# A change to a kernel

A Trainium2 kernel in Tile. Each change is traced through the code before it is run; then its result is given, and at the end why.

## The inputs

From the reference program:

~~~python
D_MODEL = 1024
BATCH = 1
SEQ = 512
DEPTH = 2
CHUNK = 64
N_MIXERS = 2
N_LAYERS_A = (DEPTH + N_MIXERS - 1) // N_MIXERS
N_LAYERS_B = DEPTH // N_MIXERS
CONV_A_WIDTH = 31
CONV_B_WIDTH = 3
N_GROUPS = 4
EXPERTS_PER_GROUP = 8
N_EXPERTS = N_GROUPS * EXPERTS_PER_GROUP
TOP_K = 2
D_EXPERT = D_MODEL // 2
ROUTE_BLOCK = 128
ALPHA = (2.0 * DEPTH) ** 0.25
BETA = (8.0 * DEPTH) ** -0.25
LN_EPS = 1e-5
kernel_name = "hybrid_conv_hmoe_deepnorm_adaln"
_drawn_inputs = setup_inputs
def setup_inputs(seed: int = 0) -> dict:
    key = jax.random.key(seed)
    ks = jax.random.split(key, 26)
    D, F = D_MODEL, D_EXPERT
    nrm = lambda k, shape, s: jax.random.normal(k, shape, jnp.float32) * s
    return {
        "x": nrm(ks[0], (BATCH, SEQ, D), 1.0),
        "c": nrm(ks[1], (BATCH, D), 1.0),
        "ada_w": nrm(ks[2], (DEPTH, D, 6 * D), 0.5 * D ** -0.5),
        "ada_b": nrm(ks[3], (DEPTH, 6 * D), 0.01),
        "a_w_in": nrm(ks[4], (N_LAYERS_A, D, 2 * D), D ** -0.5),
        "a_b_in": nrm(ks[5], (N_LAYERS_A, 2 * D), 0.01),
        "a_w_dw": nrm(ks[6], (N_LAYERS_A, CONV_A_WIDTH, D), CONV_A_WIDTH ** -0.5),
        "a_b_dw": nrm(ks[7], (N_LAYERS_A, D), 0.01),
        "a_ln_g": 1.0 + nrm(ks[8], (N_LAYERS_A, D), 0.01),
        "a_ln_b": nrm(ks[9], (N_LAYERS_A, D), 0.01),
        "a_w_out": nrm(ks[10], (N_LAYERS_A, D, D), BETA * D ** -0.5),
        "a_b_out": nrm(ks[11], (N_LAYERS_A, D), 0.01),
        "b_w_in": nrm(ks[12], (N_LAYERS_B, D, 3 * D), D ** -0.5),
        "b_w_dw": nrm(ks[13], (N_LAYERS_B, CONV_B_WIDTH, D), CONV_B_WIDTH ** -0.5),
        "b_w_out": nrm(ks[14], (N_LAYERS_B, D, D), BETA * D ** -0.5),
        "mix_ln_g": 1.0 + nrm(ks[15], (DEPTH, D), 0.01),
        "mix_ln_b": nrm(ks[16], (DEPTH, D), 0.01),
        "ffn_ln_g": 1.0 + nrm(ks[17], (DEPTH, D), 0.01),
        "ffn_ln_b": nrm(ks[18], (DEPTH, D), 0.01),
        "r_w_group": nrm(ks[19], (DEPTH, D, N_GROUPS), D ** -0.5),
        "r_b_group": nrm(ks[20], (DEPTH, N_GROUPS), 0.01),
        "r_w_expert": nrm(ks[21], (DEPTH, D, N_EXPERTS), D ** -0.5),
        "r_b_expert": nrm(ks[22], (DEPTH, N_EXPERTS), 0.01),
        "e_w_gate": nrm(ks[23], (DEPTH, N_EXPERTS, D, F), D ** -0.5),
        "e_w_up": nrm(ks[24], (DEPTH, N_EXPERTS, D, F), D ** -0.5),
        "e_w_down": nrm(ks[25], (DEPTH, N_EXPERTS, F, D), BETA * F ** -0.5),
    }
def setup_inputs(seed=0):
    import zlib
    import numpy as np
    out = dict(_drawn_inputs(seed))
    spreads = {}
    factors = {'a_b_in': 7.358,
     'a_b_dw': 4.652,
     'a_ln_g': 5.368,
     'a_ln_b': 7.573,
     'a_b_out': 3.825,
     'mix_ln_b': 2.744,
     'ffn_ln_g': 2.949,
     'ffn_ln_b': 8.099,
     'r_b_group': 4.645,
     'r_b_expert': 6.759}
    for name, (base, spread) in spreads.items():
        noise = np.random.default_rng([zlib.crc32(name.encode()), seed]).standard_normal(out[name].shape)
        drawn = base * np.exp(spread * noise) if base else spread * noise
        out[name] = __import__('jax').numpy.asarray(drawn.astype(out[name].dtype))
    for name, factor in factors.items():
        out[name] = (out[name] * factor).astype(out[name].dtype)
    return out
~~~

## The kernel

This version passes the check below.

~~~python
from collections import deque
from contextlib import ExitStack
import concourse.bass as bass
import concourse.tile as tile
from concourse import mybir
from concourse._compat import with_exitstack
F32 = mybir.dt.float32
F32R = mybir.dt.float32r
BF = mybir.dt.bfloat16
I32 = mybir.dt.int32
AF = mybir.ActivationFunctionType
OP = mybir.AluOpType
AX = mybir.AxisListType
ET = mybir.EngineType
D = 1024
SEQ = 512
KD = 8
NQ = 4
DEPTH = 2
NE = 32
NG = 4
CAP = 64
TAPS = 31
ALPHA = (2.0 * DEPTH) ** 0.25
EPS = 1e-5
RING = 6
NW2 = 21
LAST = 3
BIG = 1e30
FAR = 4096.0
PASSES = ((2, 2), (1, 1, 1, 1), (4,), (2, 2), (4,), (2, 2), (3, 1), (2, 2), (2, 2), (4,), (2, 2), (4,), (2, 2),
          (3, 1), (2, 2), (1, 1, 1, 1))
NP = len(PASSES)
SLOTS = [n for p in PASSES for n in p]
FIRST = [sum(len(p) for p in PASSES[:g]) for g in range(NP)]
RANKS = [-2, -1] + [0] * (NE - 2)
for _r, _p in enumerate(sorted(range(2, NE), key=lambda p: (-SLOTS[p], p))):
    RANKS[_p] = _r
TAPS_PE = (0, 0, 0, 0, 0, 0, 2, 11)
TAPS_G = (11, 11, 11, 11, 9, 9, 9, 7)
@with_exitstack
def trunk_kernel(ctx: ExitStack, tc: tile.TileContext, x, c, ada_w, ada_b, a_w_in, a_b_in, a_w_dw, a_b_dw,
                 a_ln_g, a_ln_b, a_w_out, a_b_out, b_w_in, b_w_dw, b_w_out, mix_ln_g, mix_ln_b, ffn_ln_g,
                 ffn_ln_b, r_w_group, r_b_group, r_w_expert, r_b_expert, e_w_gate, e_w_up, e_w_down, out,
                 dbg=None, stop=None):
    nc = tc.nc
    sb = ctx.enter_context(tc.tile_pool(name="sb", bufs=1))
    pp = ctx.enter_context(tc.tile_pool(name="pp", bufs=1, space=bass.MemoryType.PSUM))
    ctx.enter_context(tc.manual_schedule())
    V, S, G, PE = nc.vector, nc.scalar, nc.gpsimd, nc.tensor
    def T(shape, dt, tag, bufs=1):
        return sb.tile(shape, dt, name=tag, tag=tag, bufs=bufs)
    def W(shape, dt=F32):
        return sb.tile(shape, dt, name="w2", tag="w2", bufs=NW2)
    def M(shape, dt=F32):
        return sb.tile(shape, dt, name="w4", tag="w4", bufs=4)
    PB = {"a": 4, "b": 2, "c": 2}
    def P(tag, shape=(128, 512)):
        return pp.tile(list(shape), F32, name="p" + tag, tag=tag, bufs=PB[tag])
    def bc(ap, shape):
        return ap.to_broadcast(shape)
    todo, have = deque(), deque()
    state = {"out": 0}
    ids = {}
    def pump(n=RING):
        while todo and state["out"] < n:
            have.append(todo.popleft()())
            state["out"] += 1
    def unit():
        return have.popleft()
    def done(n=1):
        state["out"] -= n
        pump()
    def R(shape):
        return sb.tile(shape, F32, name="ring", tag="ring", bufs=RING)
    def u_ada(i, r, kp):
        def f():
            t = R([128, 2, 2048])
            w = ada_w[i, kp * 256:(kp + 1) * 256, r * 2048:(r + 1) * 2048].rearrange("(k p) n -> p k n", p=128)
            for z in (slice(0, 1), slice(1, 2)) if (i, r, kp) == (0, 0, 3) else (slice(0, 2),):
                nc.sync.dma_start(t[:, z], w[:, z])
            return t
        return f
    def u_ain(q):
        def f():
            t = R([128, KD, 2, 256])
            for h in (1, 0):
                nc.sync.dma_start(t[:, :, h, :], a_w_in[0, :, h * D + q * 256:h * D + q * 256 + 256]
                                  .rearrange("(k p) n -> p k n", p=128))
            return t
        return f
    def u_bin(nb):
        def f():
            t = R([128, 3, KD, 128])
            for z, part in enumerate((1, 2, 0)):
                nc.sync.dma_start(t[:, z], b_w_in[0, :, part * D + nb * 128:part * D + nb * 128 + 128]
                                  .rearrange("(k p) n -> p k n", p=128))
            return t
        return f
    def u_out(w, h):
        def f():
            t = R([128, 4, D])
            nc.sync.dma_start(t, w[h * 512:(h + 1) * 512, :].rearrange("(k p) n -> p k n", p=128))
            return t
        return f
    def experts(i, g):
        if g == 0:
            return [slice(0, 1), slice(1, 2)]
        if (i, g) not in ids:
            ids[i, g] = [bass.ds(nc.values_load(ids[i][:1, p:p + 1], engines=[ET.SP], min_val=0, max_val=NE - 1), 1)
                         for p in range(FIRST[g], FIRST[g] + len(PASSES[g]))]
        return ids[i, g]
    def u_gu(i, g, u):
        def f():
            n = 4 // len(PASSES[g])
            t = R([128, 4 // n, n, 2, 512])
            for s, e in enumerate(experts(i, g)):
                for z, w in enumerate((e_w_gate, e_w_up)):
                    nc.sync.dma_start(t[:, s, :, z, :], w[i, e, u * n * 128:(u + 1) * n * 128, :]
                                      .rearrange("o (k p) n -> p (o k) n", p=128))
            return t
        return f
    def u_dn(i, g, u):
        def f():
            n = 4 // len(PASSES[g])
            t = R([128, 4 // n, n, D])
            for s, e in enumerate(experts(i, g)):
                nc.sync.dma_start(t[:, s], e_w_down[i, e, u * n * 128:(u + 1) * n * 128, :]
                                  .rearrange("o (k p) n -> p (o k) n", p=128))
            return t
        return f
    def q_ada(i, r):
        return [u_ada(i, r, kp) for kp in range(4)]
    todo += q_ada(0, 0) + [u_ain(0)] + q_ada(0, 1) + [u_ain(1)] + q_ada(0, 2) + [u_ain(2), u_ain(3)]
    for i in range(DEPTH):
        if i == 1:
            todo += q_ada(1, 2) + [u_bin(nb) for nb in range(KD)]
        else:
            todo.append(u_ada(1, 0, 0))
        todo += [u_out((a_w_out, b_w_out)[i][0], h) for h in range(2)]
        if i == 0:
            todo += q_ada(1, 0)[1:] + q_ada(1, 1)
        for g in range(NP):
            n = len(PASSES[g])
            todo += [u_gu(i, g, u) for u in range(2 * n)] + [u_dn(i, g, u) for u in range(n)]
    rows = [W([128, 128]) for _ in range(5)]
    RC = {}
    def prow(E, t, r, ap):
        n = ap.shape[0]
        E.dma_start(rows[t][r:r + n, :], ap)
        return r + n
    r = prow(nc.sync, 0, 0, c.rearrange("o (r p) -> (o r) p", p=128))
    prow(nc.sync, 0, r, ada_b.rearrange("l (r p) -> (l r) p", p=128))
    X = T([128, NQ, D], F32, "X")
    nc.sync.dma_start(X, x[0].rearrange("(q p) d -> p q d", p=128))
    pump(1)
    r = 0
    for name, ap in (("b_in", a_b_in), ("b_dw", a_b_dw), ("ln_g", a_ln_g), ("ln_b", a_ln_b), ("b_out", a_b_out),
                     ("mg", mix_ln_g), ("mb", mix_ln_b), ("fg", ffn_ln_g), ("fb", ffn_ln_b)):
        RC[name] = r
        r = prow(nc.sync, 1, r, ap.rearrange("l (r p) -> (l r) p", p=128))
        if name == "b_out":
            pump(2)
    n1 = r
    prow(nc.sync, 2, 0, a_w_dw[0, :16].rearrange("k (r p) -> (k r) p", p=128))
    prow(nc.sync, 3, 0, a_w_dw[0, 16:].rearrange("k (r p) -> (k r) p", p=128))
    prow(nc.sync, 4, 0, b_w_dw[0].rearrange("k (r p) -> (k r) p", p=128))
    pump()
    def half(q, h):
        return X[:, q, h * 512:(h + 1) * 512]
    def load_router(i):
        t = W([128, KD, NG + NE])
        S.dma_start(t[:, :, :NG], r_w_group[i].rearrange("(k p) n -> p k n", p=128))
        S.dma_start(t[:, :, NG:], r_w_expert[i].rearrange("(k p) n -> p k n", p=128))
        return t
    IOTA = dict(allow_small_or_imprecise_dtypes=True)
    jp = W([128, 128], I32)
    G.iota(jp, pattern=[[1, 128]], base=0, channel_multiplier=-1)
    ident = T([128, 128], F32, "ident")
    V.tensor_scalar(ident, jp, 0.0, None, op0=OP.is_equal)
    before = T([128, 128], BF, "before")
    V.tensor_scalar(before, jp, 0.0, None, op0=OP.is_gt)
    ones_b = T([128, 128], BF, "ones_b")
    V.memset(ones_b, 1.0)
    mw = W([128, 128])
    V.memset(mw, 1.0 / D)
    epst = T([128, 1], F32, "epst")
    V.memset(epst, EPS)
    U = T([128, KD * SEQ], F32, "RC")
    ut = [U[:, (nb % 4) * 544:(nb % 4) * 544 + TAPS - 1 + SEQ] for nb in range(KD)]
    for nb in range(4):
        G.memset(ut[nb][:, :TAPS - 1], 0.0)
    slot = T([128, 128], F32, "slot")
    G.iota(slot, pattern=[[1, 128]], base=0, channel_multiplier=0, **IOTA)
    rev = T([128, NE], F32, "rev")
    G.iota(rev, pattern=[[-1, NE]], base=NE, channel_multiplier=0, **IOTA)
    lim = T([1, 8], F32, "lim")
    G.iota(lim, pattern=[[CAP, 8]], base=0, channel_multiplier=0, **IOTA)
    ecol = T([NE, 4], F32, "ecol")
    G.iota(ecol[:, 0:1], pattern=[[0, 1]], base=0, channel_multiplier=1, **IOTA)
    V.tensor_scalar(ecol[:, 1:2], ecol[:, 0:1], -1.0, float(NE), op0=OP.mult, op1=OP.add)
    V.tensor_scalar(ecol[:, 2:3], ecol[:, 0:1], 2.0, None, op0=OP.is_ge)
    V.tensor_scalar(ecol[:, 3:4], ecol[:, 0:1], 2.0, 0.0, op0=OP.subtract, op1=OP.min)
    rank = T([NE, NE], BF, "rank")
    cap = T([1, NE], BF, "cap")
    for p in range(NE):
        G.memset(rank[:, p:p + 1], float(RANKS[p]))
        G.memset(cap[:, p:p + 1], 32.0 * SLOTS[p])
    side = {}
    for kind in set(PASSES):
        if len(kind) > 1:
            t = side[kind] = T([128, len(kind)], F32, "side%d" % (len(side),))
            V.memset(t, 0.0)
            o = 0
            for s, n in enumerate(kind):
                for _ in range(n):
                    V.memset(t[o:o + 32, s:s + 1], 1.0)
                    o += 32
    rb = T([128, DEPTH, NG + NE], F32, "rb")
    for i in range(DEPTH):
        G.dma_start(rb[:, i, :NG], bc(r_b_group[i:i + 1, :], [128, NG]))
        G.dma_start(rb[:, i, NG:], bc(r_b_expert[i:i + 1, :], [128, NE]))
    colA = T([128, 104], F32, "colA")
    colP = T([128, n1], F32, "colP")
    dwc = W([128, TAPS * 8])
    dwb = T([128, 24], F32, "dwb")
    def columns(t, n, dst):
        p = P("b")
        PE.transpose(p[:, :n], rows[t][:n, :], ident[:n, :n])
        V.tensor_copy(dst, p[:, :n])
    def pcol(name, j, n=1):
        return colP[:, RC[name] + j:RC[name] + j + n]
    columns(0, 104, colA)
    cact = T([128, KD], F32, "cact")
    S.activation(cact, colA[:, :KD], AF.Silu)
    cw = W([128, KD, 32])
    V.tensor_copy(cw, bc(cact[:, :, None], [128, KD, 32]))
    mods = [T([128, 48], F32, f"mods{i}") for i in range(DEPTH)]
    class Ada:
        def __init__(self, i, r, tag):
            self.i, self.r, self.tag, self.k, self.p = i, r, tag, 0, None
        def step(self, n=1):
            for _ in range(n):
                if self.p is None:
                    self.p = P(self.tag)
                w = unit()
                for kk in range(2):
                    for j in range(4):
                        PE.matmul(self.p[32 * j:32 * j + 32, :], cw[:, self.k, :], w[:, kk, j * 512:(j + 1) * 512],
                                  start=self.k == 0, stop=self.k == KD - 1)
                    self.k += 1
                done()
            return self
        def copy(self):
            self.s = W([128, 512])
            S.activation(self.s, self.p, AF.Copy)
            return self
        def finish(self):
            i, r, s = self.i, self.r, self.s
            q = P(self.tag)
            for b in range(4):
                PE.transpose(q[:, b * 128:(b + 1) * 128], s[:, b * 128:(b + 1) * 128], ident)
            o = r * 16
            V.tensor_add(mods[i][:, o:o + 16].rearrange("p (j b) -> p b j", b=4),
                         q.rearrange("p (b j r) -> p b j r", b=4, r=32)[:, :, :, 0],
                         colA[:, 8 + i * 48 + o:8 + i * 48 + o + 16].rearrange("p (j b) -> p b j", b=4))
            for v in (1, 2, 4, 5):
                if v // 2 == r:
                    V.tensor_scalar(mod(i, v), mod(i, v), 1.0, None, op0=OP.add)
    def mod(i, v):
        return mods[i][:, v * 8:v * 8 + 8]
    def affine(g, b, sc, sh):
        a = T([128, KD], F32, "affA", 2)
        o = T([128, KD], F32, "affB", 2)
        V.tensor_mul(a, g, sc)
        V.tensor_mul(o, b, sc)
        V.tensor_add(o, o, sh)
        return a, o
    def row(cols, scale=1.0, tag="b"):
        res = []
        for h in range(2):
            p = P(tag)
            for b in range(4):
                PE.transpose(p[:, b * 128:(b + 1) * 128], bc(cols[:, h * 4 + b:h * 4 + b + 1], [128, 128]), ident)
            res.append(W([128, 512]))
            S.activation(res[h], p, AF.Copy, scale=scale)
        return res
    def split(hi, lo, x, E=None):
        S.activation(hi, x, AF.Copy)
        (E or V).tensor_sub(lo, x, hi.bitcast(F32))
    def mm3(p, ah, al, bh, bl, start, stop):
        PE.matmul(p, ah, bh, start=start, stop=False)
        PE.matmul(p, ah, bl, start=False, stop=False)
        PE.matmul(p, al, bh, start=False, stop=stop)
    def stats(q):
        st = T([128, 2, 6], F32, "bst", 2)
        for h in range(2):
            V.bn_stats(st[:, h, :], half(q, h))
        mv = T([128, 4], F32, "mv", 2)
        V.bn_aggr(mv[:, 0:2], st)
        S.activation(mv[:, 2:3], mv[:, 1:2], AF.Sqrt, bias=epst, scale=1.0)
        V.reciprocal(mv[:, 2:3], mv[:, 2:3])
        V.tensor_scalar(mv[:, 3:4], mv[:, 0:1], mv[:, 2:3], -1.0, op0=OP.mult, op1=OP.mult)
        return mv
    def ln(q):
        mv = stats(q)
        for h in range(2):
            S.activation(half(q, h), half(q, h), AF.Identity, bias=mv[:, 3:4], scale=mv[:, 2:3])
    def to_channels(q, a, o):
        res = []
        for h in range(2):
            p = P("b", (128, 4, 128))
            t = W([128, 4, 128])
            for b in range(4):
                k = h * 4 + b
                PE.transpose(p[:, b, :], X[:, q, k * 128:(k + 1) * 128], ident)
            for b in range(4):
                k = h * 4 + b
                if b % 2:
                    S.activation(t[:, b, :], p[:, b, :], AF.Identity, bias=o[:, k:k + 1], scale=a[:, k:k + 1])
                else:
                    V.tensor_scalar(t[:, b, :], p[:, b, :], a[:, k:k + 1], o[:, k:k + 1], op0=OP.mult, op1=OP.add)
            res.append(t)
        return res
    def scale_rows(q, a, o):
        for h in range(2):
            G.tensor_mul(half(q, h), half(q, h), a[h])
            G.tensor_add(half(q, h), half(q, h), o[h])
    class Out:
        def __init__(self, grow):
            self.w, self.grow, self.ws, self.ready = [unit(), unit()], grow, {}, -1
        def fold(self, k):
            self.ws[k] = []
            for h in range(2):
                z = self.w[k // 4][:, k % 4, h * 512:(h + 1) * 512]
                G.tensor_mul(z, z, self.grow[h])
                hi = W([128, 512], F32R)
                S.activation(hi, z, AF.Copy)
                self.ws[k].append((hi, W([128, 512], F32R), z))
        def low(self, k):
            self.ready = k
            for hi, lo, z in self.ws[k]:
                V.tensor_sub(lo, z, hi.bitcast(F32))
            if k % 4 == 3:
                done()
        def run(self, uT, pre, uh, ul, rnd, flex, turn, logits):
            def u(k):
                pre(k)
                S.activation(uh[:, k, :], uT[k // 2][:, k % 2, :], AF.Copy)
            def u_low(k):
                V.tensor_sub(ul[:, k, :], uT[k // 2][:, k % 2, :], uh[:, k, :].bitcast(F32))
            def prod(k, q):
                qs = slice(q * 128, (q + 1) * 128)
                for h in range(2):
                    mm3(acc[q, h], uh[:, k, qs], ul[:, k, qs], *self.ws[k][h][:2], start=k == 0, stop=k == KD - 1)
            u(0)
            u_low(0)
            if rnd:
                self.low(0)
                self.fold(1)
            u(1)
            if rnd:
                rnd.copy().finish()
            acc = {(q, h): P("bcaa"[q]) for q in range(NQ) for h in range(2)}
            for k in range(KD):
                if k + 2 < KD:
                    self.fold(k + 2)
                    u(k + 2)
                if k + 1 < KD:
                    u_low(k + 1)
                    if k + 1 > self.ready:
                        self.low(k + 1)
                if k < KD - LAST:
                    for q in range(NQ):
                        prod(k, q)
            for q in range(NQ):
                if q == 3:
                    turn(0)
                for k in range(KD - LAST, KD):
                    prod(k, q)
                for h in range(2):
                    V.scalar_tensor_tensor(half(q, h), half(q, h), ALPHA, acc[q, h], op0=OP.mult, op1=OP.add)
                ln(q)
            for q in range(NQ):
                logits(q)
                if q < NQ - 1:
                    turn(q + 1)
                    if flex and q < 2:
                        flex.step()
    xT = [M([128, 2, SEQ]) for _ in range(4)]
    for k in range(KD):
        p = P("a")
        for q in range(NQ):
            PE.transpose(p[:, q * 128:(q + 1) * 128], X[:, q, k * 128:(k + 1) * 128], ident)
        if k % 2:
            S.activation(xT[k // 2][:, k % 2, :], p, AF.Copy)
        else:
            V.tensor_copy(xT[k // 2][:, k % 2, :], p)
    first = Ada(0, 0, "b").step(3)
    for t, n, dst in ((1, n1, colP), (2, 128, dwc[:, :128]), (3, 120, dwc[:, 128:]), (4, 24, dwb)):
        columns(t, n, dst)
    first.step().copy().finish()
    hT = T([128, KD, SEQ], F32, "RB")
    for k in range(KD):
        V.tensor_scalar(hT[:, k, :], xT[k // 2][:, k % 2, :], mod(0, 1)[:, k:k + 1], mod(0, 0)[:, k:k + 1],
                        op0=OP.mult, op1=OP.add)
    uT = [M([128, 2, SEQ]) for _ in range(4)]
    vt = [uT[k // 2][:, k % 2, :] for k in range(KD)]
    pm = P("c")
    def conv(nb):
        u = ut[nb]
        def src(j):
            return u[:, j:j + SEQ], dwc[:, j * 8 + nb:j * 8 + nb + 1]
        ne, ng = TAPS_PE[nb], TAPS_G[nb]
        vp = W([128, 512])
        for j in range(ng):
            a, wj = src(j)
            z = W([128, 512]) if j else vp
            S.activation(z, a, AF.Copy, scale=wj)
            if j:
                G.tensor_add(vp, vp, z)
        if ne:
            pe = P("a")
            for j in range(ne):
                PE.matmul(pe, diag[nb][j // 4][:, j % 4, :], src(ng + j)[0], start=j == 0, stop=j == ne - 1)
        acc = [P("b"), P("b")]
        for n, j in enumerate(range(ng + ne, TAPS)):
            a, wj = src(j)
            if n < 2:
                V.tensor_scalar(acc[n], a, wj, 0.0 if n else pcol("b_dw", nb), op0=OP.mult, op1=OP.add)
            else:
                V.scalar_tensor_tensor(acc[n % 2], a, wj, acc[n % 2], op0=OP.mult, op1=OP.add)
        if ne:
            V.tensor_add(vp, vp, acc[1])
            V.tensor_add(vt[nb], vp, acc[0])
            V.tensor_add(vt[nb], vt[nb], pe)
        else:
            V.tensor_add(vp, vp, acc[0])
            V.tensor_add(vt[nb], vp, acc[1])
    diag = {}
    def build_diag(nb):
        diag[nb] = [W([128, 4, 128]) for _ in range(0, TAPS_PE[nb], 4)]
        for j in range(TAPS_PE[nb]):
            t = TAPS_G[nb] + j
            S.activation(diag[nb][j // 4][:, j % 4, :], ident, AF.Copy, scale=dwc[:, t * 8 + nb:t * 8 + nb + 1])
    def conv_mean(nb):
        PE.matmul(pm, mw, vt[nb], start=nb == 0, stop=nb == KD - 1)
    rounds = {1: Ada(0, 1, "c"), 3: Ada(0, 2, "c")}
    w = None
    for nb in range(KD):
        if nb % 2 == 0:
            w = unit()
        s = slice((nb % 2) * 128, (nb % 2) * 128 + 128)
        pg, pa = P("a"), P("a")
        for p, h in ((pg, 1), (pa, 0)):
            for k in range(KD):
                PE.matmul(p, w[:, k, h, s], hT[:, k, :], start=k == 0, stop=k == KD - 1)
            if h and nb - 1 in rounds:
                rounds[nb - 1].finish()
        sg = W([128, 512])
        S.activation(sg, pg, AF.Sigmoid, bias=pcol("b_in", 8 + nb), scale=1.0)
        V.scalar_tensor_tensor(ut[nb][:, TAPS - 1:], pa, pcol("b_in", nb), sg, op0=OP.add, op1=OP.mult)
        if nb % 2 == 1:
            done()
        if nb >= 2:
            conv_mean(nb - 2)
        if nb == 5:
            build_diag(6)
            build_diag(7)
        conv(nb)
        if nb in rounds:
            rounds[nb].step(4).copy()
        if nb == 6:
            rnd = Ada(1, 0, "c").step()
        if nb == 3:
            grow = row(mod(0, 2), tag="a")
            gbc = T([128, KD], F32, "cact")
            V.scalar_tensor_tensor(gbc, pcol("b_out", 0, 8), 1.0 / ALPHA, mod(0, 2), op0=OP.mult, op1=OP.mult)
        if nb == 4:
            gb = row(gbc, tag="a")
        if nb >= 4:
            for h in range(2):
                G.tensor_add(half(nb - 4, h), half(nb - 4, h), gb[h])
    aff, off = affine(pcol("mg", 0, 8), pcol("mb", 0, 8), mod(0, 4), mod(0, 3))
    res = Out(grow)
    rw = load_router(0)
    res.fold(0)
    conv_mean(KD - 2)
    conv_mean(KD - 1)
    pv = P("a", (128, 128))
    pick = W([128, NQ, 128])
    G.memset(pick, 0.0)
    for q in range(NQ):
        G.memset(pick[32 * q:32 * q + 1, q, :], 1.0)
    for k in range(KD):
        V.tensor_sub(vt[k], vt[k], pm)
        sq = W([128, 512])
        S.activation(sq, vt[k], AF.Square)
        for q in range(NQ):
            PE.matmul(pv[32 * q:32 * q + 32, :], mw[:, 32 * q:32 * q + 32], sq[:, q * 128:(q + 1) * 128],
                      start=k == 0, stop=k == KD - 1)
    rs = W([128, 128])
    S.activation(rs, pv, AF.Sqrt, bias=epst, scale=1.0)
    V.reciprocal(rs, rs)
    pr = P("a")
    for q in range(NQ):
        PE.matmul(pr[:, q * 128:(q + 1) * 128], pick[:, q, :], rs, start=True, stop=True)
    rsb = W([128, 512])
    S.activation(rsb, pr, AF.Copy)
    rnd.step(3)
    def conv_norm(k):
        V.tensor_mul(vt[k], vt[k], rsb)
        S.activation(vt[k], vt[k], AF.Silu, bias=pcol("ln_b", k), scale=pcol("ln_g", k))
    pre = conv_norm
    for i in range(DEPTH):
        if i:
            aff, off = affine(pcol("mg", i * 8, 8), pcol("mb", i * 8, 8), mod(i, 4), mod(i, 3))
            rw = load_router(i)
        L = W([128, NQ, NG + NE])
        O = T([128, NQ, NE], BF, "r_O")
        r4 = T([128, 7, NQ], F32, "r_4")
        gm, m1, m2, gw, w1, rest, kk = [r4[:, n, :] for n in range(7)]
        nh, nl = T([128, KD, SEQ], F32R, "RB"), T([128, KD, SEQ], F32R, "RC")
        flex = Ada(1, 1, "a") if i == 0 else None
        def b4(ap, n):
            return bc(ap[:, :, None], [128, NQ, n])
        hr = {}
        def turn(q):
            hr[q] = to_channels(q, aff, off)
        def logits(q):
            p = P("c")
            for k in range(KD):
                PE.matmul(p[:, :NG + NE], hr[q][k // 4][:, k % 4, :], rw[:, k, :], start=k == 0, stop=k == KD - 1)
            V.tensor_add(L[:, q, :], p[:, :NG + NE], rb[:, i, :])
            qs = slice(q * 128, (q + 1) * 128)
            split(nh[:, :, qs], nl[:, :, qs], X[:, q, :].rearrange("p (k n) -> p k n", n=128), G)
        res.run(uT, pre, nh, nl, None if i else rnd, flex, turn, logits)
        o1, o2 = W([128, NQ, NE]), W([128, NQ, NE])
        def first_max(dst, m, src, n):
            V.tensor_reduce(m, src, axis=AX.X, op=OP.max)
            V.tensor_tensor(dst, src, b4(m, n), op=OP.is_equal)
            V.tensor_mul(dst, dst, bc(rev[:, None, NE - n:], [128, NQ, n]))
            V.tensor_reduce(kk, dst, axis=AX.X, op=OP.max)
            V.tensor_tensor(dst, dst, b4(kk, n), op=OP.is_equal)
        Lg, Le = L[:, :, :NG], L[:, :, NG:]
        Leg = Le.rearrange("p q (g e) -> p q g e", g=NG)
        go = T([128, NQ, NG], F32, "r_go")
        first_max(go, gm, Lg, NG)
        V.tensor_scalar(go, go, -1.0, BIG, op0=OP.add, op1=OP.mult)
        V.tensor_add(Leg, Leg, bc(go[:, :, :, None], [128, NQ, NG, NE // NG]))
        first_max(o1, m1, Le, NE)
        V.scalar_tensor_tensor(Le, o1, -BIG, Le, op0=OP.mult, op1=OP.add)
        first_max(o2, m2, Le, NE)
        V.tensor_add(O, o1, o2)
        arow = row(pcol("mg", i * 8, 8), ALPHA)
        brow = row(pcol("mb", i * 8, 8), ALPHA)
        GF = row(mod(i, 5))
        if flex:
            flex.step()
        cnt = P("b")
        for q in range(NQ):
            PE.matmul(cnt[:, :NE], ones_b, O[:, q, :], start=q == 0, stop=q == NQ - 1)
        cntc = P("b")
        for q in range(NQ):
            PE.matmul(cntc[:NE, :1], O[:, q, :], ones_b[:, :1], start=q == 0, stop=q == NQ - 1)
        pos = P("a", (128, NQ, 128))
        for q in range(NQ):
            for j in range(q):
                PE.matmul(pos[:, q, :NE], ones_b, O[:, j, :], start=j == 0, stop=False)
            PE.matmul(pos[:, q, :NE], before, O[:, q, :], start=q == 0, stop=True)
        if flex:
            flex.step().copy()
        rk = W([NE, 3, NE])
        kc = T([NE, 2], F32, "r_kc")
        V.memset(rk[:, 1, :], 1.0)
        V.scalar_tensor_tensor(rk[:, 0, :], cnt[:NE, :NE], 2.0 * NE, rev[:NE, :], op0=OP.mult, op1=OP.add)
        V.scalar_tensor_tensor(kc[:, 1:2], cntc[:NE, :1], 2.0 * NE, ecol[:, 1:2], op0=OP.mult, op1=OP.add)
        S.activation(kc[:, 0:1], cntc[:NE, :1], AF.Copy)
        VW = W([128, 2, NQ, NE])
        V.scalar_tensor_tensor(VW[:, 0], pos[:, :, :NE], FAR, O, op0=OP.add, op1=OP.mult)
        V.tensor_scalar(VW[:, 0], VW[:, 0], -FAR, None, op0=OP.add)
        V.scalar_tensor_tensor(rk[:, 2, 2:], rk[:, 0, 2:], kc[:, 1:2], rk[:, 1, 2:], op0=OP.is_gt, op1=OP.mult,
                               accum_out=kc[:, 1:2])
        V.tensor_scalar(kc[:, 1:2], kc[:, 1:2], ecol[:, 2:3], ecol[:, 3:4], op0=OP.mult, op1=OP.add)
        perm = rk[:, 0, :]
        V.tensor_scalar(perm, rank, kc[:, 1:2], None, op0=OP.is_equal)
        def by_place(z, tag):
            p = P("a")
            for q in range(NQ):
                PE.transpose(p[:NE, q * 128:(q + 1) * 128], VW[:, z, q, :], ident)
            t = W([NE, 512])
            S.activation(t, p[:NE, :], AF.Copy)
            p = P("a", (128, NQ, 128))
            for q in range(NQ):
                PE.matmul(p[:, q, :NE], t[:, q * 128:(q + 1) * 128], perm, start=True, stop=True)
            d = T([128, NQ, NE], F32, tag)
            V.tensor_copy(d, p[:, :, :NE])
            return d
        Vd = by_place(0, "Vd")
        pid = P("a")
        PE.matmul(pid[:1, :NE], ecol[:, 0:1], perm, start=True, stop=True)
        PE.matmul(pid[:1, NE:2 * NE], kc[:, 0:1], perm, start=True, stop=True)
        def hits(dst, e):
            V.tensor_tensor(dst, bc(slot[:, None, :dst.shape[2]], dst.shape), bc(e[:, :, None], dst.shape),
                            op=OP.is_equal)
        def onehot(Q):
            t = [W([128, 2, 256], F32R) for _ in range(2)]
            for h in range(2):
                o = 0
                for g in (2 * Q, 2 * Q + 1):
                    s = 0
                    while s < len(PASSES[g]):
                        n = PASSES[g].count(PASSES[g][s])
                        c = 32 * PASSES[g][s]
                        e = FIRST[g] + s
                        sh = [128, 2, n, c]
                        V.tensor_tensor(t[h][:, :, o:o + n * c].rearrange("p q (n c) -> p q n c", c=c),
                                        bc(slot[:, None, None, :c], sh), bc(Vd[:, 2 * h:2 * h + 2, e:e + n, None], sh),
                                        op=OP.is_equal)
                        s += n
                        o += n * c
            return t
        def gather(oh, dst, k0):
            p = P("c", (128, 2, 256))
            for k in (k0, k0 + 1):
                for q in range(NQ):
                    for z, src in enumerate((nh, nl)):
                        PE.matmul(p[:, k - k0], src[:, k, q * 128:(q + 1) * 128], oh[q // 2][:, q % 2, :],
                                  start=q == 0 and z == 0, stop=q == NQ - 1 and z == 1)
            k = k0
            S.activation(dst[k // 4][:, k % 4], p[:, 0], AF.Identity, bias=off[:, k:k + 1], scale=aff[:, k:k + 1])
            k = k0 + 1
            V.tensor_scalar(dst[k // 4][:, k % 4], p[:, 1], aff[:, k:k + 1], off[:, k:k + 1], op0=OP.mult, op1=OP.add)
        ohs = [onehot(0)]
        ids[i] = T([1, NE], I32, "ids")
        V.tensor_copy(ids[i], pid[:1, :NE])
        nbf = W([1, 2, NE, 8])
        V.tensor_tensor(nbf[:, 0], bc(lim[:, None, :], [1, NE, 8]), bc(cap[:, :, None], [1, NE, 8]), op=OP.add)
        V.tensor_tensor(nbf[:, 1], bc(pid[:1, NE:2 * NE, None], [1, NE, 8]), nbf[:, 0], op=OP.is_gt)
        xes = [[M([128, 4, 256]) for _ in range(2)]]
        for k in range(0, KD, 2):
            gather(ohs[0], xes[0], k)
        if flex:
            flex.finish()
        def weights_by_place():
            ge = T([128, NQ, NG], F32, "r_ge")
            V.tensor_sub(ge, Lg, b4(gm, NG))
            S.activation(ge, ge, AF.Exp)
            V.tensor_sub(m2, m2, m1)
            S.activation(m2, m2, AF.Exp)
            V.tensor_reduce(gw, ge, axis=AX.X, op=OP.add)
            V.reciprocal(gw, gw)
            V.tensor_scalar(w1, m2, 1.0, None, op0=OP.add)
            V.reciprocal(w1, w1)
            V.tensor_mul(w1, w1, gw)
            V.tensor_mul(m2, m2, w1)
            V.tensor_mul(o1, o1, b4(w1, NE))
            V.tensor_mul(o2, o2, b4(m2, NE))
            V.tensor_add(VW[:, 1], o1, o2)
            d = by_place(1, "Wd")
            nbs = W([1, NE + 1])
            V.tensor_reduce(nbs[:, :NE], nbf[:, 1], axis=AX.X, op=OP.add)
            V.tensor_reduce(nbs[:, NE:], nbs[:, :NE], axis=AX.X, op=OP.max)
            V.tensor_copy(nbi, nbs)
            ohs.append(onehot(1))
            return d
        nbi = T([1, NE + 1], I32, "nbi")
        for q in range(NQ):
            scale_rows(q, arow, brow)
        if dbg is not None and stop == f"mix{i}":
            nc.sync.dma_start(dbg.rearrange("(q p) d -> p q d", p=128), X)
            return
        def cmat(ohq, C=None):
            p = P("c")
            for q in range(NQ):
                PE.transpose(p[:, q * 128:(q + 1) * 128], ohq(q), ident)
            if C is None:
                C = W([128, 512], F32R)
            S.activation(C, p, AF.Copy)
            return C
        def slot_weights(ohq, e, kind):
            n = len(kind)
            p = P("c")
            for q in range(NQ):
                PE.matmul(p[:, :n], ohq(q), Wd[:, q, e:e + n], start=q == 0, stop=q == NQ - 1)
            w = T([128, 5], F32, "ws", 4)
            if n == 1:
                V.tensor_copy(w[:, 4:5], p[:, :1])
            else:
                V.scalar_tensor_tensor(w[:, :n], p[:, :n], 1.0, side[kind], op0=OP.mult, op1=OP.mult,
                                       accum_out=w[:, 4:5])
            return w[:, 4:5]
        def finish_rows(q):
            for h in range(2):
                V.tensor_mul(half(q, h), half(q, h), arow[h])
                G.tensor_add(half(q, h), half(q, h), brow[h])
            nc.sync.dma_start(out[0, q * 128:(q + 1) * 128, :], X[:, q, :])
        def add_out(q, d, p):
            V.tensor_add(half(q, d), half(q, d), p)
        def combine(pend, j):
            if pend is not None:
                C, ys = pend
                q, d = divmod(j, 2)
                p = P("b")
                for z in range(2):
                    PE.matmul(p, C[:, q * 128:(q + 1) * 128], ys[d][z], start=z == 0, stop=z == 1)
                add_out(q, d, p)
        def block(e, rest, eid, tiles):
            (C, yh, yl, oh), (xa, xb), ox, wt = tiles
            t = oh.rearrange("p (q c) -> p q c", q=NQ)
            for s in range(2):
                hits(t[:, :, s * CAP:(s + 1) * CAP], rest)
            w = slot_weights(lambda q: t[:, q, :].bitcast(F32), e, (4,))
            cmat(lambda q: t[:, q, :].bitcast(F32), C)
            for h, xt in enumerate((xa, xb)):
                p = P("c")
                for q in range(NQ):
                    for z, src in enumerate((nh, nl)):
                        PE.matmul(p.rearrange("p (k n) -> p k n", n=128), t[:, q, :],
                                  src[:, 4 * h:4 * h + 4, q * 128:(q + 1) * 128], start=q == 0 and z == 0,
                                  stop=q == NQ - 1 and z == 1)
                S.activation(xt, p, AF.Copy)
                p = P("c", (128, 4, 128))
                for b in range(4):
                    PE.transpose(p[:, b, :], xt[:, b * 128:(b + 1) * 128], ident)
                for b in range(4):
                    k = h * 4 + b
                    S.activation(ox[h][:, b], p[:, b, :], AF.Identity, bias=off[:, k:k + 1], scale=aff[:, k:k + 1])
            p = P("c")
            for k in range(KD):
                for z, src in enumerate((e_w_gate, e_w_up)):
                    S.dma_start(wt[:, z, :], src[i, eid, k * 128:(k + 1) * 128, :].rearrange("o p n -> p (o n)"))
                for f in range(2):
                    PE.matmul(p[f * 64:f * 64 + 64, :], ox[k // 4][:, k % 4, :CAP], wt[:, :, f * 256:(f + 1) * 256],
                              start=k == 0, stop=k == KD - 1)
            S.activation(xa[:, :256], p[:, :256], AF.Silu)
            V.tensor_mul(xa[:, :256], xa[:, :256], p[:, 256:])
            p = P("c")
            for b in range(2):
                PE.transpose(p[:, b * 128:(b + 1) * 128], xa[:, b * 128:(b + 1) * 128], ident)
            V.tensor_copy(xb[:, :256], p[:, :256])
            p = P("c")
            for f in range(4):
                o = f % 2 * 128 + f // 2 * 64
                S.dma_start(wt.rearrange("p a b -> p (a b)"),
                            e_w_down[i, eid, f * 128:(f + 1) * 128, :].rearrange("o p n -> p (o n)"))
                for d in range(2):
                    PE.matmul(p[d * 64:d * 64 + 64, :], xb[:, o:o + 64], wt[:, d, :], start=f == 0, stop=f == 3)
            for d in range(2):
                z = slice(d * 64, d * 64 + 64)
                V.scalar_tensor_tensor(xa[z], p[z], w[z], GF[d][z], op0=OP.mult, op1=OP.mult)
            split(yh, yl, xa)
            for q in range(NQ):
                for d in range(2):
                    p = P("b")
                    z = slice(d * 64, d * 64 + 64)
                    for j in range(2):
                        PE.matmul(p, C[z, q * 128:(q + 1) * 128], (yh, yl)[j][z], start=j == 0, stop=j == 1)
                    add_out(q, d, p)
        def blocks(j):
            return nc.values_load(nbi[:1, j:j + 1], min_val=0, max_val=SEQ // CAP)
        def beyond():
            most = blocks(NE)
            with tc.If(most > 0):
                tiles = ([W([128, 512], F32R) for _ in range(4)], [W([128, 512]) for _ in range(2)],
                         [W([128, 4, 128]) for _ in range(2)], M([128, 2, 512]))
                for e in range(NE):
                    n = blocks(e)
                    with tc.If(n > 0):
                        eid = bass.ds(nc.values_load(ids[i][:1, e:e + 1], engines=[ET.Activation], min_val=0,
                                                     max_val=NE - 1), 1)
                        V.tensor_scalar(rest, Vd[:, :, e], float(CAP - 32 * SLOTS[e]), None, op0=OP.add)
                        with tc.For_i(0, n):
                            V.tensor_scalar(rest, rest, -float(CAP), None, op0=OP.add)
                            block(e, rest, eid, tiles)
        pend = None
        for g, kind in enumerate(PASSES):
            Q, j = divmod(g, 2)
            ns = len(kind)
            per = 4 // ns
            cols, o = [], 0
            for n in kind:
                cols.append((32 * o, 32 * (o + n)))
                o += n
            ohq = lambda q: ohs[Q][q // 2][:, q % 2, j * 128:(j + 1) * 128].bitcast(F32)
            if g == NP - 1:
                beyond()
            pgu = [P("a"), P("a")]
            for k in range(KD):
                if k % per == 0:
                    w = unit()
                for z in range(2):
                    for s, (a, b) in enumerate(cols):
                        PE.matmul(pgu[z][a:b, :], xes[Q][k // 4][:, k % 4, j * 128 + a:j * 128 + b],
                                  w[:, s, k % per, z, :], start=k == 0, stop=k == KD - 1)
                if k % per == per - 1:
                    done()
                if k:
                    combine(pend, k - 1)
                if g == 0 and k == 2:
                    Wd = weights_by_place()
                if g == NP - 1 and k == 6:
                    arow, brow = row(pcol("fg", i * 8, 8)), row(pcol("fb", i * 8, 8))
                if k == 5:
                    ws = slot_weights(ohq, FIRST[g], kind)
                    C = cmat(ohq)
            hid = W([128, 512])
            S.activation(hid, pgu[0], AF.Silu)
            V.tensor_mul(hid, hid, pgu[1])
            combine(pend, 7)
            if Q + 1 < NP // 2:
                if j == 0:
                    xes.append([M([128, 4, 256]) for _ in range(2)])
                gather(ohs[Q + 1], xes[Q + 1], 4 * j)
            pt = P("c")
            for b in range(4):
                PE.transpose(pt[:, b * 128:(b + 1) * 128], hid[:, b * 128:(b + 1) * 128], ident)
            hT = W([128, 512])
            V.tensor_copy(hT, pt)
            if Q + 1 < NP // 2:
                gather(ohs[Q + 1], xes[Q + 1], 4 * j + 2)
            pd = [P("a"), P("a")]
            for f in range(4):
                if f % per == 0:
                    w = unit()
                for d in range(2):
                    for s, (a, b) in enumerate(cols):
                        PE.matmul(pd[d][a:b, :], hT[:, f * 128 + a:f * 128 + b],
                                  w[:, s, f % per, d * 512:(d + 1) * 512], start=f == 0, stop=f == 3)
                if f % per == per - 1:
                    done()
            ys = []
            for d in range(2):
                y = W([128, 512])
                V.scalar_tensor_tensor(y, pd[d], ws, GF[d], op0=OP.mult, op1=OP.mult)
                yh, yl = W([128, 512], F32R), W([128, 512], F32R)
                split(yh, yl, y)
                ys.append((yh, yl))
            pend = (C, ys)
            if j == 1 and Q + 2 < NP // 2:
                ohs.append(onehot(Q + 2))
        if dbg is not None and stop == f"moe{i}":
            for j in range(8):
                combine(pend, j)
            nc.sync.dma_start(dbg.rearrange("(q p) d -> p q d", p=128), X)
            return
        if i == DEPTH - 1:
            for q in range(NQ):
                for d in range(2):
                    combine(pend, 2 * q + d)
                ln(q)
                if q:
                    finish_rows(q - 1)
            finish_rows(NQ - 1)
            break
        aff, off = affine(pcol("fg", i * 8, 8), pcol("fb", i * 8, 8), mod(1, 1), mod(1, 0))
        hh = T([128, KD, SEQ], F32R, "RB")
        hl = T([128, KD, SEQ], F32R, "RC")
        uT = [M([128, 2, SEQ]) for _ in range(4)]
        rnd = Ada(1, 2, "c")
        def channels(q):
            qs = slice(q * 128, (q + 1) * 128)
            for h, t in enumerate(to_channels(q, aff, off)):
                split(hh[:, 4 * h:4 * h + 4, qs], hl[:, 4 * h:4 * h + 4, qs], t, G if h else V)
        for q in range(NQ):
            for d in range(2):
                combine(pend, 2 * q + d)
            ln(q)
            if q:
                channels(q - 1)
                rnd.step()
        channels(NQ - 1)
        for q in range(NQ):
            scale_rows(q, arow, brow)
        def weights(nb):
            w = unit()
            res = []
            for z in range(3):
                for h in range(2):
                    s = W([128, 4, 128], F32R), W([128, 4, 128], F32R)
                    split(*s, w[:, z, 4 * h:4 * h + 4, :])
                    res.append(s)
            done()
            return res
        rnd.step().copy()
        nxt = weights(0)
        for nb in range(KD):
            ws = nxt
            pw = [P("a") for _ in range(3)]
            for qs in (slice(0, 256), slice(256, 512)) if nb == 0 else (slice(0, 512),):
                for z in range(3):
                    for k in range(KD):
                        wh, wl = ws[2 * z + k // 4]
                        mm3(pw[z][:, qs], wh[:, k % 4, :], wl[:, k % 4, :], hh[:, k, qs], hl[:, k, qs], start=k == 0,
                            stop=k == KD - 1)
            if nb + 1 < KD:
                nxt = weights(nb + 1)
            if nb == 0:
                rnd.finish()
            if nb == 3:
                grow = row(mod(1, 2), tag="c")
            sg = W([128, 512])
            S.activation(sg, pw[0], AF.Copy)
            u = W([128, SEQ])
            V.tensor_mul(u, sg, pw[1])
            t = W([128, 512])
            V.tensor_scalar(t, u, dwb[:, 16 + nb:17 + nb], None, op0=OP.mult)
            for j in (1, 2):
                V.scalar_tensor_tensor(t[:, j:], u[:, :SEQ - j], dwb[:, (2 - j) * 8 + nb:(2 - j) * 8 + nb + 1], t[:, j:],
                                       op0=OP.mult, op1=OP.add)
            V.tensor_mul(uT[nb // 2][:, nb % 2, :], t, pw[2])
        res = Out(grow)
        for k in range(2):
            res.fold(k)
            res.low(k)
        pre = lambda k: None
_INS = ['x', 'c', 'ada_w', 'ada_b', 'a_w_in', 'a_b_in', 'a_w_dw', 'a_b_dw', 'a_ln_g', 'a_ln_b', 'a_w_out', 'a_b_out',
        'b_w_in', 'b_w_dw', 'b_w_out', 'mix_ln_g', 'mix_ln_b', 'ffn_ln_g', 'ffn_ln_b', 'r_w_group', 'r_b_group',
        'r_w_expert', 'r_b_expert', 'e_w_gate', 'e_w_up', 'e_w_down']
_OUTS = [((1, 512, 1024), 'float32')]
def kernel(**inputs):
    import numpy as _np
    import concourse.bacc as _bacc
    import concourse.tile as _tile
    from concourse import mybir as _mybir
    from concourse.bass_utils import run_bass_kernel_spmd as _run
    nc = _bacc.Bacc("TRN2", target_bir_lowering=False, num_devices=1)
    arrays, args = {}, []
    for name in _INS:
        a = _np.ascontiguousarray(inputs[name])
        arrays[f"in_{name}_dram"] = a
        args.append(nc.dram_tensor(f"in_{name}_dram", a.shape, _mybir.dt.from_np(a.dtype), kind="ExternalInput").ap())
    for i, (shape, dtype) in enumerate(_OUTS):
        dt = _mybir.dt.from_np(_np.dtype(dtype))
        args.append(nc.dram_tensor(f"out_{i}_dram", shape, dt, kind="ExternalOutput").ap())
    with _tile.TileContext(nc) as tc:
        trunk_kernel(tc, *args)
    r = _run(nc, [arrays], core_ids=[0])
    got = tuple(r.results[0][f"out_{i}_dram"] for i in range(len(_OUTS)))
    return got[0]
~~~

## The check

Each version is built for the chip and then run in the instruction-level simulator with its race detector on. The run must end, and the outputs must be finite and agree with the reference within bounds. A version can fail by a data race, a semaphore race, a deadlock, NaN or inf, wrong values, a read of memory that it has not written, or a refusal by the build. The simulator fills memory that was never written with NaN and refuses most reads of bytes that still belong to an earlier tile. Tile gives a tile its slot at its first write; tiles of one tag take their slots in the order in which the code first writes them, while other ready work may be reordered; a deadlock over slots is found when the kernel is built.

## Change 1, to the kernel above

~~~diff
--- before.py
+++ after.py
@@ -36,8 +36,8 @@
 RANKS = [-2, -1] + [0] * (NE - 2)
 for _r, _p in enumerate(sorted(range(2, NE), key=lambda p: (-SLOTS[p], p))):
     RANKS[_p] = _r
-TAPS_PE = (0, 0, 0, 0, 0, 0, 2, 11)
-TAPS_G = (11, 11, 11, 11, 9, 9, 9, 7)
+TAPS_PE = (0, 0, 0, 0, 0, 0, 0, 11)
+TAPS_G = (11, 11, 11, 11, 11, 11, 11, 8)
 @with_exitstack
 def trunk_kernel(ctx: ExitStack, tc: tile.TileContext, x, c, ada_w, ada_b, a_w_in, a_b_in, a_w_dw, a_b_dw,
                  a_ln_g, a_ln_b, a_w_out, a_b_out, b_w_in, b_w_dw, b_w_out, mix_ln_g, mix_ln_b, ffn_ln_g,
@@ -343,7 +343,7 @@
                 V.tensor_sub(lo, z, hi.bitcast(F32))
             if k % 4 == 3:
                 done()
-        def run(self, uT, pre, uh, ul, rnd, flex, turn, logits):
+        def run(self, uT, pre, uh, ul, extra, turn, logits):
             def u(k):
                 pre(k)
                 S.activation(uh[:, k, :], uT[k // 2][:, k % 2, :], AF.Copy)
@@ -355,12 +355,12 @@
                     mm3(acc[q, h], uh[:, k, qs], ul[:, k, qs], *self.ws[k][h][:2], start=k == 0, stop=k == KD - 1)
             u(0)
             u_low(0)
-            if rnd:
+            if extra:
                 self.low(0)
                 self.fold(1)
             u(1)
-            if rnd:
-                rnd.copy().finish()
+            if extra:
+                extra()
             acc = {(q, h): P("bcaa"[q]) for q in range(NQ) for h in range(2)}
             for k in range(KD):
                 if k + 2 < KD:
@@ -382,11 +382,9 @@
                     V.scalar_tensor_tensor(half(q, h), half(q, h), ALPHA, acc[q, h], op0=OP.mult, op1=OP.add)
                 ln(q)
             for q in range(NQ):
-                logits(q)
                 if q < NQ - 1:
                     turn(q + 1)
-                    if flex and q < 2:
-                        flex.step()
+                logits(q)
     xT = [M([128, 2, SEQ]) for _ in range(4)]
     for k in range(KD):
         p = P("a")
@@ -478,9 +476,6 @@
             V.scalar_tensor_tensor(gbc, pcol("b_out", 0, 8), 1.0 / ALPHA, mod(0, 2), op0=OP.mult, op1=OP.mult)
         if nb == 4:
             gb = row(gbc, tag="a")
-        if nb >= 4:
-            for h in range(2):
-                G.tensor_add(half(nb - 4, h), half(nb - 4, h), gb[h])
     aff, off = affine(pcol("mg", 0, 8), pcol("mb", 0, 8), mod(0, 4), mod(0, 3))
     res = Out(grow)
     rw = load_router(0)
@@ -492,6 +487,8 @@
     G.memset(pick, 0.0)
     for q in range(NQ):
         G.memset(pick[32 * q:32 * q + 1, q, :], 1.0)
+    warm = T([128, 1], F32, "warm")
+    S.activation(warm, epst, AF.Sqrt)
     for k in range(KD):
         V.tensor_sub(vt[k], vt[k], pm)
         sq = W([128, 512])
@@ -501,13 +498,20 @@
                       start=k == 0, stop=k == KD - 1)
     rs = W([128, 128])
     S.activation(rs, pv, AF.Sqrt, bias=epst, scale=1.0)
+    S.activation(warm, epst, AF.Silu)
     V.reciprocal(rs, rs)
+    rnd.step()
     pr = P("a")
     for q in range(NQ):
         PE.matmul(pr[:, q * 128:(q + 1) * 128], pick[:, q, :], rs, start=True, stop=True)
     rsb = W([128, 512])
     S.activation(rsb, pr, AF.Copy)
-    rnd.step(3)
+    rnd.step(2)
+    def add_bias():
+        rnd.copy()
+        for q in range(NQ):
+            for h in range(2):
+                G.tensor_add(half(q, h), half(q, h), gb[h])
     def conv_norm(k):
         V.tensor_mul(vt[k], vt[k], rsb)
         S.activation(vt[k], vt[k], AF.Silu, bias=pcol("ln_b", k), scale=pcol("ln_g", k))
@@ -534,7 +538,7 @@
             V.tensor_add(L[:, q, :], p[:, :NG + NE], rb[:, i, :])
             qs = slice(q * 128, (q + 1) * 128)
             split(nh[:, :, qs], nl[:, :, qs], X[:, q, :].rearrange("p (k n) -> p k n", n=128), G)
-        res.run(uT, pre, nh, nl, None if i else rnd, flex, turn, logits)
+        res.run(uT, pre, nh, nl, None if i else add_bias, turn, logits)
         o1, o2 = W([128, NQ, NE]), W([128, NQ, NE])
         def first_max(dst, m, src, n):
             V.tensor_reduce(m, src, axis=AX.X, op=OP.max)
@@ -552,11 +556,8 @@
         V.scalar_tensor_tensor(Le, o1, -BIG, Le, op0=OP.mult, op1=OP.add)
         first_max(o2, m2, Le, NE)
         V.tensor_add(O, o1, o2)
-        arow = row(pcol("mg", i * 8, 8), ALPHA)
-        brow = row(pcol("mb", i * 8, 8), ALPHA)
-        GF = row(mod(i, 5))
         if flex:
-            flex.step()
+            flex.step(2)
         cnt = P("b")
         for q in range(NQ):
             PE.matmul(cnt[:, :NE], ones_b, O[:, q, :], start=q == 0, stop=q == NQ - 1)
@@ -569,7 +570,8 @@
                 PE.matmul(pos[:, q, :NE], ones_b, O[:, j, :], start=j == 0, stop=False)
             PE.matmul(pos[:, q, :NE], before, O[:, q, :], start=q == 0, stop=True)
         if flex:
-            flex.step().copy()
+            flex.step(2)
+            flex.copy()
         rk = W([NE, 3, NE])
         kc = T([NE, 2], F32, "r_kc")
         V.memset(rk[:, 1, :], 1.0)
@@ -641,6 +643,7 @@
         for k in range(0, KD, 2):
             gather(ohs[0], xes[0], k)
         if flex:
+            rnd.finish()
             flex.finish()
         def weights_by_place():
             ge = T([128, NQ, NG], F32, "r_ge")
@@ -665,11 +668,6 @@
             ohs.append(onehot(1))
             return d
         nbi = T([1, NE + 1], I32, "nbi")
-        for q in range(NQ):
-            scale_rows(q, arow, brow)
-        if dbg is not None and stop == f"mix{i}":
-            nc.sync.dma_start(dbg.rearrange("(q p) d -> p q d", p=128), X)
-            return
         def cmat(ohq, C=None):
             p = P("c")
             for q in range(NQ):
@@ -795,8 +793,17 @@
                                   w[:, s, k % per, z, :], start=k == 0, stop=k == KD - 1)
                 if k % per == per - 1:
                     done()
-                if k:
+                if g == 1:
+                    if k == 0:
+                        arow, brow = row(pcol("mg", i * 8, 8), ALPHA), row(pcol("mb", i * 8, 8), ALPHA)
+                        for q in range(NQ):
+                            scale_rows(q, arow, brow)
+                    for item in {3: (0,), 4: (1, 2), 5: (3, 4), 6: (5, 6)}.get(k, ()):
+                        combine(pend, item)
+                elif k:
                     combine(pend, k - 1)
+                if g == 0 and k == 6:
+                    GF = row(mod(i, 5))
                 if g == 0 and k == 2:
                     Wd = weights_by_place()
                 if g == NP - 1 and k == 6:
~~~

### Trace

1. The diff in order.
- TAPS_PE and TAPS_G: blocks 4, 5 and 6 move to 11 scalar/GpSimd taps. Block 6 loses its PE taps. Block 7 keeps 11 PE taps and goes from 7 to 8 G taps.
- `Out.run` takes `extra` in place of `rnd` and `flex`. `turn(q + 1)` now precedes `logits(q)`, and the flex steps leave the loop.
- The `gb` adds into X move from the conv loop to `add_bias`.
- A `warm` tile [128,1] with two activations is new.
- `rnd.step(3)` becomes `step()` plus `step(2)`, and `rnd.finish()` moves behind the first gathers.
- The flex steps become 2 and 2 in routing.
- The arow, brow and GF rows and `scale_rows` move into the pass loop. Combines of pass 1 are regrouped.
- The `mix` debug exit is dropped.

2. Taps. For nb=6, `range(0, 0, 4)` gives an empty `diag[6]`, and `if ne:` skips its use. V takes j=11..30, which is 20 taps, and the `else` branch sums acc[0] and acc[1]. For nb=7, the G path takes j=0..7, the PE takes j=8..18 and V takes 19..30. `t = TAPS_G[nb] + j` gives 8..18, equal to `src(ng + j)`. For nb=4 the split is 11+20=31. Every tap is used once, with its own weight.

3. Does an Ada round pop the wrong ring unit? The queue holds u_ada(1,0,0), two u_out, three u_ada(1,0,·), four u_ada(1,1,·), then the six units of pass 0. Consumption is: nb=6 one step, `Out` two, `rnd.step()` plus `step(2)` three, flex 2+2. This is the same order. After flex's fourth `done()`, the pump can reach exactly six units, the four gu and two dn of g=0, which use static slices. u_gu(i,1,0), which needs `ids[i]`, is pumped at the first `done()` of pass 0, after `V.tensor_copy(ids[i], ...)`. No early lookup occurs.

4. Bias into X. Which X is read first? `add_bias` runs in `run` after `u(1)`, before any `scalar_tensor_tensor(half(q, h), half(q, h), ALPHA, acc[q, h], ...)`. The transposes into xT were long before, and nothing between reads X. `gb` was written at nb=4 by `row`. GpSimd adds SBUF to SBUF, so no PSUM operand arises, and Tile tracks the G-to-V edge on X. The closure's `rnd` is still Ada(1,0): the rebinding to Ada(1,2) comes after the MoE. In layer 1 `extra` is None, and folds 0 and 1 were lowered beforehand.

5. PSUM tag c (2 slots). rnd.p is held from nb=6 and pm from nb=2. pm ends at the last `V.tensor_sub(vt[k], vt[k], pm)`, and rnd.p ends at `rnd.copy()`, which precedes acc[1,0] and acc[1,1]. So both c slots become free from earlier work. Later `rnd.finish()` takes a c tile after four gathers that S and V have evacuated. flex.p takes an `a` slot only after acc for q=2 and 3 were read, and it ends at `flex.copy()`. With pos and one by_place tile that is at most three of four.

6. Does the longer life of rnd.s and gb fill the 21 w2 slots? Before acc in `run`: cw 1, grow 2, rw 1, gb 2, rsb 1, ws[0] and ws[1] up to 8, rnd.s 1, which is 16. At k=5: ws 5, 6, 7 take 12, plus cw, rw, rsb, rnd.s and grow 2, which is 18. Older ws are released by PE products already issued. At `turn(0)`: 12, hr[0] 2, cw, rw, rnd.s, which is 17. After the last products the twelve go, and the new order holds two hr pairs: 4 plus cw, rw, L, rnd.s, which is 8. In routing: cw, L, o1, o2, rnd.s, flex.s, rk, VW, a by_place tile, two onehots, nbf, about 12, with the six row tiles absent. No later instruction is needed to free a slot.

7. Moved rows. GF is made at g=0, k=6, and first read in the `ys` loop of the same pass, after k=7. mods[i] columns 40..47 are complete: layer 0 at nb=4, layer 1 at nb=0 of the b projection. `row` uses tag b, which is idle since pend is None. Are arow and brow named before use? At g=1, k=0 they are built and `scale_rows` uses them at once. No earlier printed line in the layer reads them. Last-pass use rebinds them at k=6, and `finish_rows` and the later `scale_rows` read those.

8. Order on X in passes. nh and nl were split from the unscaled X in `logits`, and gathers read only those. Scaling comes at g=1, k=0. Combines of pass 0 come at k=3 (0), k=4 (1,2), k=5 (3,4), k=6 (5,6), and 7 after the loop: eight halves once each, all after scaling. Pass 2 onward follows `elif k`. w2 at this point: cw 1, ohs[0] and ohs[1] 4, C 1, ys 4, GF 2, rows 4, which is 16. The new C and hid make 18, and hT makes 19. The rows' release waits only on G work issued at k=0. Closed.

9. `warm`: a growth of one column under a nearly full SBUF, so bytes. w2 43008, w4 16384, ring 98304, X, RB and RC 49152: 206848. Small tiles sum to 5664 raw, about 5952 when each is rounded to 32 bytes. The total is 212800, and 212832 with warm, against about 208 KiB, the usable figure the Trainium skill gives for SBUF. It fits narrowly. Both activations read `epst`, memset early, and nothing reads `warm`. Sqrt(1e-5) and Silu(1e-5) are finite. The two writes sit on ScalarE's one queue, with Tile holding the order.

10. `turn(q+1)` before `logits(q)`: it reads X of q+1 after `ln(q+1)`, and `hr[q]` exists from the prior turn. Of the PSUM tags only b and c are used, and each tile's reads come before the next tile of its tag is written, so no cycle over PSUM slots. `rnd.finish()` writes mods[1] columns 0..15, plus 1.0 on v=1, first read by `affine(..., mod(1, 1), mod(1, 0))` after the MoE.

11. Weighing. The riskiest new access is the later in-place scaling of X against the combines of pass 0; `if k == 0` against `{3: (0,), ...}` closes it. The second is the bytes for `warm`, which fit narrowly. Arithmetic is only reassociated in the conv sums. The forecast is that the version runs through and agrees with the reference.

Verdict before the run: it passes the check (chance of passing: 87 in 100).

### Result

The version passed the check.

## Why change 1 passed

A near version deadlocked:

~~~text
DeadlockException: Deadlock detected!
Tile pc_1298 (needed by I-1326, InstMatmult from kernel.py::292) is waiting for a slot of tag 'c' of pool 'pp' (bufs=2); all of that tag's slots are held by pc_1054, pc_1297.
Tile w2_1423 (needed by I-1424, InstActivation from kernel.py::338) is waiting for a slot of tag 'w2' (without tag= or offset=, a tile's tag is its name) of pool 'sb' (bufs=21); all of that tag's slots are held by w2_1146, w2_1150, w2_1152, w2_1154, w2_1156, w2_1243, w2_1277, w2_1279, w2_1281, w2_1283, w2_1304, w2_1306, w2_1308, w2_1310, w2_1342, w2_1344, w2_1346, w2_1348, w2_1380, w2_1384, w2_224.
[cut]
~~~

From that version to this one:

~~~diff
--- before.py
+++ after.py
@@ -359,6 +359,7 @@
                 self.low(0)
                 self.fold(1)
+            u(1)
+            if extra:
                 extra()
-            u(1)
             acc = {(q, h): P("bcaa"[q]) for q in range(NQ) for h in range(2)}
             for k in range(KD):
@@ -508,4 +509,5 @@
     rnd.step(2)
     def add_bias():
+        rnd.copy()
         for q in range(NQ):
             for h in range(2):
@@ -570,5 +572,4 @@
         if flex:
             flex.step(2)
-            rnd.copy()
             flex.copy()
         rk = W([NE, 3, NE])
~~~

The place that decides is PSUM tag `c`, which has two slots (`PB = {"a": 4, "b": 2, "c": 2}`). In `run`, `acc = {(q, h): P("bcaa"[q]) ...}` takes both for q=1, while `rnd`'s accumulator has held one since nb=6. The line that keeps it right is `rnd.copy()` at the head of `add_bias`: it is the last reader of `rnd.p`, and `extra()` runs before `acc`. `pm`, the other holder, ends at `V.tensor_sub(vt[k], vt[k], pm)`.

The near version lacked that line and had `rnd.copy()` after `flex.step(2)`, in the routing code behind `run`. The diff also puts `u(1)` ahead of `extra()`, but `u(1)` uses no PSUM tile. Its message fits: `pc_1298` waits for `c`, held by `pc_1054` and `pc_1297`. These are likely `acc[1, 1]`, `rnd.p` and `acc[1, 0]`; the message does not name the variables. The copy that would free `pc_1054` came, in program order, after the products into `acc[1, 1]` and their evacuation, so the wait closed on itself. The `w2` line is likely a consequence: all 21 slots are held, with weight halves unreleased because the products had stopped.

The rule, that a tile waits until a slot of its tag is released, comes from the message and the code's `bufs`. The near version gave no program, so nothing reached a chip.

The original kernel was protected by `rnd.copy().finish()` at the same point.

The trace in hindsight. Step 5 decided it: it names both holders of `c` and states that `rnd.copy()` precedes `acc[1,0]` and `acc[1,1]`, which is the line the near version lacked. Recounted: step 6's 16, 18, 17 and 8; step 8's 16, 18 and 19; step 9's 206848, 5664 and 5952; step 3's six units. The trace's last step ranks the X scaling and the bytes for `warm` above the `c` slots, though the near run broke at `c`. The pass settles the doubts over `w2` room, SBUF bytes and the order of scaling and combines in this build; it settles nothing about the chip.

To carry over. When the evacuation of a PSUM accumulator is moved, compare its last reader's place in program order with the next burst of tiles that takes every slot of that tag.
